# A change to a kernel

A Trainium2 kernel in Tile. Each change is traced through the code before it is run; then its result is given, and at the end why.

## The inputs

From the reference program:

~~~python
D_MODEL = 1024
BATCH = 1
SEQ = 512
DEPTH = 2
N_MIXERS = 4
N_MEM = 256
EPS = 1e-6
NEG = -1e30
D_FF = ((8 * D_MODEL // 3 + 255) // 256) * 256
POOL_WINDOWS = (2, 4, 8, 16)
POOL_GROUP = D_MODEL // len(POOL_WINDOWS)
NSA_HEADS = 16
NSA_KV_HEADS = 4
NSA_HEAD_DIM = D_MODEL // NSA_HEADS
NSA_CMP_BLOCK = 32
NSA_CMP_STRIDE = 16
NSA_SEL_BLOCK = 64
NSA_N_SELECT = 16
NSA_WINDOW = 512
NSA_CMP_HIDDEN = 4 * NSA_HEAD_DIM
NSA_Q_BLOCK = 64
NSA_KV_WIDTH = NSA_KV_HEADS * NSA_HEAD_DIM
NSA_FORCE = 1e4
NSA_IN_WIDTH = D_MODEL + 6 * NSA_KV_WIDTH + 3 * NSA_HEADS
GLA_HEADS = 4
GLA_DK = D_MODEL // 2 // GLA_HEADS
GLA_DV = D_MODEL // GLA_HEADS
GLA_GATE_RANK = 16
GLA_TAU = 16.0
GLA_CHUNK = 64
GLA_IN_WIDTH = 2 * GLA_HEADS * GLA_DK + 2 * GLA_HEADS * GLA_DV + GLA_GATE_RANK
CONV_WIDTH = 31
XATTN_HEADS = 4
XATTN_HEAD_DIM = D_MODEL // XATTN_HEADS
kernel_name = "hybrid_pool_nsa_gla_conv_macaron"
F32 = jnp.float32
~~~

The reference program's inputs, by name, type and shape:

~~~text
x: float32 [1, 512, 1024]
mem: float32 [1, 256, 1024]
ffn1_norm: float32 [2, 1024]
ffn1_w_in: float32 [2, 1024, 5632]
ffn1_w_out: float32 [2, 2816, 1024]
mix_norm: float32 [2, 1024]
xattn_norm: float32 [2, 1024]
mem_norm: float32 [2, 1024]
xattn_w_q: float32 [2, 1024, 1024]
xattn_w_kv: float32 [2, 1024, 2048]
xattn_w_o: float32 [2, 1024, 1024]
ffn2_norm: float32 [2, 1024]
ffn2_w_in: float32 [2, 1024, 5632]
ffn2_w_out: float32 [2, 2816, 1024]
pool_w: float32 [1, 4, 256, 256]
pool_b: float32 [1, 1024]
pool_scale: float32 [1, 1024]
nsa_w_in: float32 [1, 1024, 2608]
nsa_cmp_pos: float32 [1, 2, 32, 64]
nsa_cmp_w1: float32 [1, 2, 2048, 256]
nsa_cmp_w2: float32 [1, 2, 256, 64]
nsa_w_o: float32 [1, 1024, 1024]
gla_w_in: float32 [0, 1024, 3088]
gla_w_gate_up: float32 [0, 16, 512]
gla_b_gate: float32 [0, 512]
gla_norm: float32 [0, 256]
gla_w_o: float32 [0, 1024, 1024]
conv_w_in: float32 [0, 1024, 2048]
conv_b_in: float32 [0, 2048]
conv_dw: float32 [0, 31, 1024]
conv_b_dw: float32 [0, 1024]
conv_ln_g: float32 [0, 1024]
conv_ln_b: float32 [0, 1024]
conv_w_out: float32 [0, 1024, 1024]
conv_b_out: float32 [0, 1024]
final_norm: float32 [1024]
~~~

## The kernel

This version passes the check below. Parts that the changes do not touch are left out, as marked.

~~~python
import numpy as np
import concourse.bass as bass
import concourse.tile as tile
from concourse import mybir
from concourse.masks import make_identity, make_causal_mask
F32 = mybir.dt.float32
F32R = mybir.dt.float32r
BF16 = mybir.dt.bfloat16
AF = mybir.ActivationFunctionType
ALU = mybir.AluOpType
AX = mybir.AxisListType
P = 128
D = 1024
S = 512
NMEM = 256
DK = D // P
DFF = 2816
FK = DFF // P
NT = S // P
# ... lines 20 to 22 left out
POOL_WINDOWS = (2, 4, 8, 16)
XH = 4
XDH = D // XH
NG = 4
NR = 4
DH = 64
KVW = NG * DH
NCMP = 31
CB = 32
HID = 256
COL_KC = D
COL_VC = D + KVW
COL_KS = D + 2 * KVW
COL_VS = D + 3 * KVW
COL_KW = D + 4 * KVW
COL_VW = D + 5 * KVW
# ... lines 39 to 44 stand in the diff
    for k in range(k0, k1):
        for name, c0 in outs:
            yield (name, k * P, c0, P)
def segs_dense(outs, k0=0, k1=DK):
# ... lines 49 to 60 left out
def segs_memk(l, hd):
    yield from segs_dense(cols(f"xattn_w_kv/{l}", hd * XDH, 2))
# ... lines 63 to 65 left out
            yield (f"xattn_w_kv/{l}", k * P, D + half * 512, 512)
def segs_xattn(l):
    q, o = cols(f"xattn_w_q/{l}", 0, DK), cols(f"xattn_w_o/{l}", 0, DK)
    yield from segs_first(q[:4], 0, DK)
# ... lines 70 to 77 stand in the diff
W_NSA = "nsa_w_in/0"
def segs_nsa_v(br):
    for k in range(DK):
        yield (W_NSA, k * P, COL_VW if br else COL_VS, KVW + 48 * br)
# ... lines 82 to 87 left out
def segs_nsa_k(g):
    yield from segs_dense([("nsa_w_k", g * P)])
def segs_nsa_q(g, c):
    yield from segs_dense(cols(W_NSA, g * 256 + c * P, 1))
# ... lines 92 to 105 stand in the diff
    yield from segs_dense(cols(W_NSA, COL_KC, 2))
    yield from segs_dense(cols(W_NSA, COL_VC, 2))
    yield from segs_nsa_v(1)
    yield from segs_nsa_w1(0)
    yield from segs_nsa_k(0)
    yield from segs_nsa_q(0, 0)
    yield from segs_nsa_w2(0)
    yield from segs_nsa_w1(1)
    yield from segs_nsa_q(0, 1)
    yield from segs_nsa_w2(1)
    for g in range(NG):
# ... lines 117 to 120 left out
    yield from segs_dense(cols("nsa_w_o/0", 0, DK), 6, 8)
def all_segs():
    for l in range(DEPTH):
        yield from segs_ffn("ffn1", l)
# ... lines 125 to 133 stand in the diff
        yield from segs_ffn("ffn2", l)
def plan():
    tiles, cur, n, off = [], [], 0, 0
    for s in all_segs():
# ... lines 138 to 140 left out
            cur, n = [], 0
        cur.append(s)
        n += s[3]
    tiles.append((cur, off, n))
# ... lines 145 to 151 stand in the diff
        self.pos = 0
        self.raw, self.hl = [], []
        self.use_pool = False
    def load(self, n):
        while len(self.raw) < min(n, len(TILES)):
            _, off, w = TILES[len(self.raw)]
            r = self.raw_pool.tile([P, WT], F32, name="wraw")
# ... lines 159 to 161 left out
    def split(self, n):
        while len(self.hl) < min(n, len(TILES)):
            self.load(len(self.hl) + self.RAW)
            t = len(self.hl)
            w = TILES[t][2]
            self.hl.append(self.hl_pool.tile([P, 2, WT], F32R, name="whl"))
# ... lines 168 to 172 left out
    def low(self, t):
        w, hl = TILES[t][2], self.hl[t]
        eng = self.nc.gpsimd if self.use_pool and t % 2 else self.nc.vector
        eng.tensor_sub(hl[:, 1, :w], self.raw[t][:, :w], hl[:, 0, :w].bitcast(F32))
    def take(self, *seg):
# ... lines 178 to 180 left out
        if j == 0:
            self.split(t + self.AHEAD + 1)
        self.pos += 1
        c = sum(s[3] for s in segs[:j])
        hl = self.hl[t]
        return hl[:, 0, c:c + seg[3]], hl[:, 1, c:c + seg[3]]
class Kernel:
# ... lines 188 to 202 left out
    def bank(self, name="ps"):
        return self.psum.tile([P, 512], F32, name=name, tag="ps")
# ... lines 205 to 212 left out
    def run(self):
        tc, nc = self.tc, self.nc
        pool = tc.tile_pool
        with pool(name="const", bufs=1) as const, pool(name="tmps", bufs=5) as self.tmps, \
                pool(name="small", bufs=4) as self.small, pool(name="bc", bufs=1) as self.bc, \
                pool(name="xg", bufs=DK) as self.xgp, \
                pool(name="raw", bufs=Stream.RAW) as rawp, pool(name="hl", bufs=Stream.HL) as hlp, \
                pool(name="psum", bufs=8, space=bass.MemoryType.PSUM) as self.psum:
            self.const = const
            self.ws = Stream(nc, self.wts, rawp, hlp)
            self.identf = const.tile([P, P], F32, name="identf")
            make_identity(nc, self.identf)
            self.ones = const.tile([P, 1], F32, name="ones")
            nc.gpsimd.memset(self.ones, 1.0)
            self.eps = const.tile([P, 1], F32, name="eps")
            nc.gpsimd.memset(self.eps, EPS)
            warm = const.tile([P, 1], F32, name="warm")
            nc.scalar.activation(warm, self.eps, AF.Silu)
            self.vecsb = const.tile([P, len(VECS) * DK], F32, name="vecsb")
            nc.scalar.dma_start(self.vecsb, self.vecs)
            self.x = [const.tile([P, S], F32, name=f"x{k}") for k in range(DK)]
            self.xg = [None] * DK
            for k in range(DK):
# ... lines 236 to 248 stand in the diff
            self.ffn("ffn2", 1, None, final=True)
            assert self.ws.pos == len(self.ws.where)
    def b2(self, name, dtype=F32R):
        return self.att.tile([P, S], dtype, name=name, tag="b2", bufs=self.n_b2)
    def b4(self, name):
        return self.att.tile([P, 2, S], F32R, name=name, tag="b4", bufs=4)
    def b8(self, name):
        return self.att.tile([P, 4 * S], F32R, name=name, tag="b8", bufs=3)
    def pair(self, name):
        return self.b2(name), self.b2(name)
    def gained(self, k, g):
        nc = self.nc
        t = self.xgp.tile([P, 2, S], F32R, name="xg")
        gc = self.vec(g, k)
        nc.scalar.activation(t[:, 0, :], self.x[k], AF.Copy, scale=gc)
        nc.vector.scalar_tensor_tensor(t[:, 1, :], self.x[k], gc, t[:, 0, :].bitcast(F32),
                                       op0=ALU.mult, op1=ALU.subtract)
        self.xg[k] = (t[:, 0, :], t[:, 1, :])
    def squared(self, k, eng=None):
        nc = self.nc
        if k == 0:
            self.sqsum = self.bc.tile([P, S], F32, name="sqsum")
            nc.scalar.activation(self.sqsum, self.x[k], AF.Square)
        else:
            sq = self.tmp("sq")
            nc.scalar.activation(sq, self.x[k], AF.Square)
            (eng or nc.vector).tensor_add(self.sqsum, self.sqsum, sq)
    def stage_x(self, k, g, eng=None):
# ... lines 277 to 280 left out
        self.squared(k, eng)
    def rms_cols(self, sums, nt, tag):
        nc = self.nc
        ps = self.bank("psn")
        for i in range(nt):
            for j, sq in enumerate(sums):
                nc.tensor.matmul(ps[:, i:i + 1], sq[:, i * P:(i + 1) * P], self.ones, start=j == 0,
                                 stop=j == len(sums) - 1)
        sd = self.small.tile([P, nt], F32, name="sd")
        nc.scalar.activation(sd, ps[:, :nt], AF.Sqrt, bias=self.eps, scale=1.0 / D)
        rcol = self.small.tile([P, nt], F32, name="rcol" + tag, bufs=1 if tag else 2)
        nc.vector.reciprocal(rcol, sd)
        return rcol
    def spread(self, rcol, nt):
        pb = self.bank("psb")
        for i in range(nt):
            self.nc.tensor.transpose(pb[:, i * P:(i + 1) * P], rcol[:, i:i + 1].to_broadcast([P, P]), self.identf)
        return pb[:, :nt * P]
    def norm_a(self):
        self.rcol = self.rms_cols([self.sqsum], NT, "")
    def norm_b(self):
        self.rbc = self.bc.tile([P, S], F32, name="rbc")
        self.nc.scalar.copy(self.rbc, self.spread(self.rcol, NT))
    def first(self, pss, outs, xs, k0=0, k1=DK, hooks=None):
        for k in range(k0, k1):
            if hooks and k in hooks:
                hooks[k]()
            for ps, (name, c0) in zip(pss, outs):
                self.mm3(ps, self.ws.take(name, k * P, c0, P), xs[k], k == 0, k == DK - 1)
    def dense_steps(self, ps, out, xs, k0=0, k1=DK):
        for k in range(k0, k1):
            w = self.ws.take(out[0], k * P, out[1], P)
# ... lines 313 to 319 stand in the diff
    def ffn(self, f, l, gnext, opening=False, mid=(), final=False):
        nc = self.nc
        mid = iter(mid)
        with self.tc.tile_pool(name="ht", bufs=FK, reuse_waits="tile") as htp:
            hT = []
            def act(psg, psu):
                g, u = self.tmp("g"), self.tmp("u")
                nc.vector.tensor_mul(g, psg, self.rbc)
                nc.scalar.activation(g, g, AF.Silu)
                nc.vector.tensor_mul(u, psu, self.rbc)
                nc.vector.tensor_mul(u, u, g)
                h = htp.tile([P, 2, S], F32R, name="hT")
                self.split((h[:, 0, :], h[:, 1, :]), u)
                hT.append((h[:, 0, :], h[:, 1, :]))
            outs = ffn_outs(f, l)
            pss = [self.bank("psf") for _ in range(4)]
            if opening:
                for k in range(2):
                    self.gained(k, f"{f}_norm/{l}")
                    self.ws.split(k + 1)
                hooks = {k: lambda k=k: self.gained(k + 2, f"{f}_norm/{l}") for k in range(DK - 2)}
                self.first(pss, outs[:4], self.xg, hooks=hooks)
                for k in range(DK):
                    self.squared(k)
            else:
                self.first(pss, outs[:4], self.xg, hooks={3: self.norm_a, 5: self.norm_b})
                act(*pss[:2])
                act(*pss[2:])
            for i in range(2, FK):
                psg, psu = self.bank("psg"), self.bank("psu")
                self.dense(psg, outs[2 * i], self.xg)
                if opening and i == 2:
                    self.norm_a()
                self.dense(psu, outs[2 * i + 1], self.xg)
                if opening and i == 2:
                    self.norm_b()
# ... lines 356 to 358 left out
            for m, out in enumerate(cols(f"{f}_w_out/{l}", 0, DK)):
                ps = self.bank("psy")
                self.dense(ps, out, hT, 0, FK)
                nc.vector.scalar_tensor_tensor(self.x[m], ps, 0.5, self.x[m], op0=ALU.mult, op1=ALU.add)
                if final:
                    self.stage_out(m)
                else:
                    self.stage_x(m, gnext)
                next(mid, None)
    def stage_out(self, k):
# ... lines 369 to 376 left out
        y = self.xgp.tile([P, S], F32, name="y", tag="xg")
        nc.scalar.activation(y, self.x[k], AF.Copy, scale=self.vec("final_norm", k))
        self.y.append(y)
        if k == DK - 1:
            row = self.spread(self.rms_cols([self.sqsum, sq], NT, ""), NT)
            rbc = self.bc.tile([P, S], F32, name="rbc")
            nc.scalar.copy(rbc, row)
            for j in range(DK):
                if j % 4 == 3:
                    nc.gpsimd.tensor_mul(self.y[j], self.y[j], rbc)
# ... lines 387 to 390 left out
    def mem_prep(self, l):
        nc = self.nc
        self.mg = []
        for k2 in range(DK // 2):
# ... lines 395 to 397 left out
            for b in range(2):
                gc = self.vec(f"mem_norm/{l}", 2 * k2 + b)
                nc.scalar.activation(t[:, 0, b, :], m[:, b, :], AF.Copy, scale=gc)
                nc.vector.scalar_tensor_tensor(t[:, 1, b, :], m[:, b, :], gc, t[:, 0, b, :].bitcast(F32),
                                               op0=ALU.mult, op1=ALU.subtract)
# ... lines 403 to 419 left out
    def mem_k(self, l, hd):
        nc = self.nc
        if hd == 0:
            self.kT = []
        if hd % 2 == 0:
            self.kpair = [self.b4("kT").rearrange("p h (c n) -> p h c n", n=NMEM) for _ in range(2)]
# ... lines 426 to 436 stand in the diff
        for half in range(2):
            ps = [self.bank("psv") for _ in range(2)]
            for k in range(DK):
                wv = self.ws.take(f"xattn_w_kv/{l}", k * P, D + half * 512, 512)
# ... lines 441 to 473 stand in the diff
        nc.vector.scalar_tensor_tensor(t[1], p, gc, t[0].bitcast(F32), op0=ALU.mult, op1=ALU.subtract)
# ... lines 475 to 514 stand in the diff
    def xattn(self, l, gnext):
        nc = self.nc
        q, oT, prs, pTs = [None] * DK, [], {}, {}
        rq = self.small.tile([P, NT], F32, name="rq", bufs=2)
        def norm():
            self.norm_a()
            nc.vector.tensor_scalar(rq, self.rcol, XDH ** -0.5, None, op0=ALU.mult)
# ... lines 522 to 525 left out
        def proj(c):
            ps = self.bank("psq")
            self.dense(ps, qouts[c], self.xg)
            qsplit(c, ps)
        def scores(hd):
            pr = []
            sums = self.small.tile([P, NT], F32, name="sums")
            for i2 in range(2):
                ps = self.bank("pss").rearrange("p (b n) -> p b n", b=2)
                for b in range(2):
                    i = 2 * i2 + b
                    for dc in range(2):
                        a = tuple(t[:, i * P:(i + 1) * P] for t in q[2 * hd + dc])
                        self.mm3(ps[:, b, :], a, tuple(t[:, dc, :] for t in self.kT[hd]), dc == 0, dc == 1)
                mx = self.small.tile([P, 2], F32, name="mx")
                nc.vector.tensor_reduce(mx, ps, axis=AX.X, op=ALU.max)
                nm = self.small.tile([P, 2], F32, name="nm")
                nc.vector.scalar_tensor_tensor(nm, mx, -1.0, rq[:, 2 * i2:2 * i2 + 2], op0=ALU.mult, op1=ALU.mult)
                p2 = self.b2("prx", F32).rearrange("p (b n) -> p b n", b=2)
                for b in range(2):
                    i = 2 * i2 + b
                    nc.scalar.activation(p2[:, b, :], ps[:, b, :], AF.Exp, bias=nm[:, b:b + 1],
                                         scale=rq[:, i:i + 1], accum_out=sums[:, i:i + 1])
                    pr.append(p2[:, b, :])
            prs[hd] = pr, sums
        def normalised(hd):
            pr, sums = prs[hd]
            nc.vector.reciprocal(sums, sums)
            for i in range(NT):
                nc.gpsimd.tensor_scalar(pr[i], pr[i], sums[:, i:i + 1], 1.0, op0=ALU.mult, op1=ALU.mult)
        def transposed(hd):
            pr = prs[hd][0]
            pT = self.b8("pTx").rearrange("p (k l n) -> p k l n", k=2, l=2)
            for kb in range(2):
                ps = self.bank("pst")
                for i in range(NT):
                    nc.tensor.transpose(ps[:, i * P:(i + 1) * P], pr[i][:, kb * P:(kb + 1) * P], self.identf)
                self.split((pT[:, kb, 0, :], pT[:, kb, 1, :]), ps)
            pTs[hd] = pT
        def values(hd):
            pT = pTs[hd]
            for dc in range(2):
                ps = self.bank("pso")
                c0 = (hd % 2) * 256 + dc * P
                for kb in range(2):
                    self.mm3(ps, tuple(t[:, c0:c0 + P] for t in self.v[kb][hd // 2]),
                             (pT[:, kb, 0, :], pT[:, kb, 1, :]), kb == 0, kb == 1)
                t = self.pair("ox")
                self.split(t, ps)
                oT.append(t)
# ... lines 576 to 612 left out
    def nsa(self, gnext):
        nc, small, att = self.nc, self.small, self.att
        xg = self.xg
        self.ws.use_pool = True
        rq = att.tile([P, NT], F32, name="rqn")
        def norm():
# ... lines 619 to 626 left out
        for r in range(NR):
            m = maskc[r * CB:(r + 1) * CB, :]
            nc.gpsimd.affine_select(out=m, in_=m, compare_op=ALU.is_ge, fill=NEG, base=-(CB - 1),
                                    pattern=[[1, S]], channel_multiplier=-(CB // 2))
        anyv = att.tile([P, 1], F32, name="anyv")
        nc.gpsimd.memset(anyv, 1.0)
        nc.gpsimd.affine_select(out=anyv, in_=anyv, compare_op=ALU.is_ge, fill=0.0, base=-(CB - 1),
                                pattern=[[0, 1]], channel_multiplier=1)
        bmask = att.tile([P, NR], F32, name="bmask")
        nc.gpsimd.memset(bmask, 1.0)
        nc.gpsimd.affine_select(out=bmask, in_=bmask, compare_op=ALU.is_ge, fill=0.0, base=0,
                                pattern=[[-CB, NR]], channel_multiplier=1)
        nc.gpsimd.affine_select(out=bmask, in_=bmask, compare_op=ALU.is_ge, fill=0.0, base=CB - 1,
                                pattern=[[CB, NR]], channel_multiplier=-1)
        pos = att.tile([P, 2, 32], F32, name="pos")
        nc.sync.dma_start(pos, self.posd)
        gt = att.tile([P, NT, 48], F32, name="gates")
# ... lines 644 to 648 left out
        def vproj(br, hooks):
            n = KVW + 48 * br
            ps = [self.bank("psv") for _ in range(NT)]
            for k in range(DK):
                if k in hooks:
                    hooks[k]()
                wv = self.ws.take(W_NSA, k * P, COL_VW if br else COL_VS, n)
                for i in range(NT):
                    self.mm3(ps[i][:, :n], tuple(t[:, i * P:(i + 1) * P] for t in xg[k]), wv, k == 0, k == DK - 1)
            for i in range(NT):
                rc = self.rcol[:, i:i + 1]
                pv = ps[i][:, :KVW].rearrange("p (g d) -> p g d", g=NG)
                t = self.b2("nv").rearrange("p (g d) -> p g d", g=NG)
                vh, vl = t[:, :, :DH], t[:, :, DH:]
                nc.scalar.activation(vh, pv, AF.Copy, scale=rc)
                nc.vector.scalar_tensor_tensor(vl, pv, rc, vh.bitcast(F32), op0=ALU.mult, op1=ALU.subtract)
                if br:
                    nc.scalar.activation(gt[:, i, :], ps[i][:, KVW:n], AF.Sigmoid, scale=rc)
                v[br].append(t)
        def blocks(kv):
            kc = [self.b8("kc").rearrange("p (c n) -> p c n", c=16) for _ in range(2)]
            for pr in range(2):
                ps = self.bank("psc")
                self.dense(ps, (W_NSA, (COL_VC if kv else COL_KC) + pr * P), xg)
                kf = self.tmp("kf")
                nc.vector.tensor_mul(kf, ps, self.rbc)
                for b in range(2):
                    g = 2 * pr + b
                    blk = self.tmp("blk")
                    nc.gpsimd.memset(blk, 0.0)
                    blk3 = blk.rearrange("p (c n) -> p c n", n=CB)
                    half = slice(b * 64, (b + 1) * 64)
                    src = kf[half].rearrange("p (n c q) -> p q c n", q=2, c=8)
                    for q in range(2):
                        for n0 in range(2):
                            nc.vector.tensor_add(
                                blk3[q * 64:(q + 1) * 64, n0 * 8:(n0 + 1) * 8, :NCMP], src[:, q, :, n0:n0 + NCMP],
                                pos[half, kv, n0 * 16 + q:(n0 + 1) * 16:2][:, :, None].to_broadcast([64, 8, NCMP]))
                    self.split([t[:, :, g * CB:(g + 1) * CB] for t in kc], blk3)
            return kc
        def hidden(kv, kc):
            ps = self.bank("psh")
            for c in range(16):
                w1 = self.ws.take("nsa_cmp_w1", kv * 2048 + c * P, 0, HID)
                self.mm3(ps[:, :HID], [t[:, c, :] for t in kc], w1, c == 0, c == 15)
            hid = self.tmp("hid")
            nc.scalar.activation(hid[:, :HID], ps[:, :HID], AF.Gelu_apprx_tanh)
            return hid
        def hidden_t(hid):
            pt = self.bank("pst")
            for c in range(2):
                nc.tensor.transpose(pt[:, c * P:(c + 1) * P], hid[:, c * P:(c + 1) * P], self.identf)
            return pt[:, :HID]
        def w2(kv):
            return [self.ws.take("nsa_cmp_w2", kv * 256 + c * P, 0, P) for c in range(2)]
        def cmp_k_hidden(hid):
            hT = self.pair("hidT")
            self.split([t[:, :HID] for t in hT], hidden_t(hid))
            return hT
        def cmp_k(hT):
            ps = self.bank("psk")
            for c, w in enumerate(w2(0)):
                self.mm3(ps[:, :P], w, [t[:, c * P:(c + 1) * P] for t in hT], c == 0, c == 1)
            for g in range(NG):
                self.split([kcz[g][:, hl, ZC:ZC + CB] for hl in range(2)], ps[:, g * CB:(g + 1) * CB])
        vz = []
        def cmp_v_hidden(hid):
            hR = [self.b8("hR").rearrange("p (u m) -> p u m", m=P)[:, :2 * NG, :] for _ in range(2)]
            src = hidden_t(hid).rearrange("p (u n) -> p u n", n=CB)[:, :, None, :].to_broadcast([P, 2 * NG, NR, CB])
            self.split([t.rearrange("p u (r n) -> p u r n", n=CB) for t in hR], src)
            return hR
        def cmp_v(hR, w):
            w = [[t[:, None, :].to_broadcast([P, 2, P]) for t in wc] for wc in w]
            for g2 in range(2):
                ps = self.bank("psv").rearrange("p (g a n) -> p g a n", g=2, a=2)
                for b in range(2):
                    for c in range(2):
                        self.mm3(ps[:, b], [t[:, c * NG + 2 * g2 + b, :] for t in hR], w[c], c == 0, c == 1)
                for b in range(2):
                    vm = self.tmp("vm").rearrange("p (r d) -> p r d", r=NR * 2)[:, :NR, :]
                    nc.vector.tensor_mul(vm, ps[:, b, 0, None, :DH].to_broadcast([P, NR, DH]),
                                         bmask[:, :, None].to_broadcast([P, NR, DH]))
# ... lines 731 to 734 left out
        def kproj(g):
            ps = self.bank("psk")
            yield from self.dense_steps(ps, ("nsa_w_k", g * P), xg)
            kf = self.tmp("kf")
            nc.vector.tensor_mul(kf, ps, self.rbc)
            t = [self.b4("kst") for _ in range(2)]
            for br in range(2):
                src = kf[br * 64:(br + 1) * 64]
# ... lines 743 to 748 stand in the diff
                yield from self.dense_steps(ps, (W_NSA, g * 256 + c * P), xg)
                for b in range(2):
# ... lines 751 to 756 stand in the diff
                yield from self.dense_steps(ps, out, oT, k0, k1)
# ... lines 758 to 793 stand in the diff
            for r in range(NR):
                kk = kcz[g][:, :, ZC - r * CB:ZC - r * CB + P]
                for hl in range(2):
                    nc.tensor.matmul(ps, kk[:, hl], qst[g, r], start=False, stop=r == NR - 1 and hl == 1)
            t = self.tmp("sc")
            nc.scalar.copy(t, ps)
            return t
        def cmp_softmax(sc):
            ps = self.bank("psc")
            for i in range(NT):
                nc.tensor.transpose(ps[:, i * P:(i + 1) * P], sc[:, i * P:(i + 1) * P], self.identf)
            mx = small.tile([P, NT * NR], F32, name="mxc", bufs=2)
            p3 = ps.rearrange("p (u n) -> p u n", n=CB)
            nc.vector.tensor_reduce(mx, p3, axis=AX.X, op=ALU.max)
            t = self.tmp("pc")
            t3 = t.rearrange("p (u n) -> p u n", n=CB)
            nc.vector.tensor_sub(t3, p3, mx[:, :, None].to_broadcast([P, NT * NR, CB]))
            for i in range(NT):
                nc.scalar.activation(t[:, i * P:(i + 1) * P], t[:, i * P:(i + 1) * P], AF.Exp, scale=rq[:, i:i + 1])
            return t
        def cmp_normalised(g, t):
            t3 = t.rearrange("p (u n) -> p u n", n=CB)
            sm = small.tile([P, NT * NR], F32, name="smc", bufs=2)
            nc.vector.tensor_reduce(sm, t3, axis=AX.X, op=ALU.add)
            nc.vector.reciprocal(sm, sm)
            sm4 = sm.rearrange("p (i r) -> p i r", i=NT)
            nc.vector.tensor_mul(sm4, sm4, gt[:, :, g * 12:(g + 1) * 12:3])
            nc.vector.tensor_mul(t3, t3, sm[:, :, None].to_broadcast([P, NT * NR, CB]))
        def cmp_transposed(t):
            pt = self.bank("pst")
            for i in range(NT):
                nc.tensor.transpose(pt[:, i * P:(i + 1) * P], t[:, i * P:(i + 1) * P], self.identf)
            pT = self.pair("pTc")
            self.split(pT, pt)
            return pT
        def softmax(g, r, i):
            nk = (i + 1) * P
            if i < 2:
                both = self.bank("pss").rearrange("p (b n) -> p b n", b=2)
                ps = [both[:, 0], both[:, 1]]
                p2 = self.b2("pr", F32).rearrange("p (b n) -> p b n", b=2)
                pr = [p2[:, 0], p2[:, 1]]
            else:
                ps = [self.bank("pss") for _ in range(2)]
                pr = [self.b2("pr", F32) for _ in range(2)]
            mx = small.tile([P, 2], F32, name="mxn")
            sums = small.tile([P, 2], F32, name="smn")
# ... lines 841 to 852 left out
            nc.vector.tensor_scalar(mx, mx, rq[:, i:i + 1], -1.0, op0=ALU.mult, op1=ALU.mult)
            for br in range(2):
                nc.scalar.activation(pr[br][:, :nk], ps[br][:, :nk], AF.Exp, bias=mx[:, br:br + 1],
                                     scale=rq[:, i:i + 1], accum_out=sums[:, br:br + 1])
            return pr, sums
        def normalised(g, r, i, pr, sums):
            nk = (i + 1) * P
            h = g * NR + r
            nc.vector.reciprocal(sums, sums)
            for br in range(2):
                nc.gpsimd.tensor_scalar(pr[br][:, :nk], pr[br][:, :nk], sums[:, br:br + 1],
                                        gt[:, i, h * 3 + 1 + br:h * 3 + 2 + br], op0=ALU.mult, op1=ALU.mult)
        def transposed(i, pr, pT):
            for br in range(2):
                pt = self.bank("pst")
                for j in range(i + 1):
                    nc.tensor.transpose(pt[:, j * P:(j + 1) * P], pr[br][:, j * P:(j + 1) * P], self.identf)
                src = pt[:, :(i + 1) * P].rearrange("p (j n) -> p j n", n=P)
                c0 = (i % 2) * P
                self.split([pT[br][:, hl, :i + 1, c0:c0 + P] for hl in range(2)], src)
        def values(g, r, i2, pTc, pT, ps):
            c0 = i2 * 256
            for hl in range(2):
                nc.tensor.matmul(ps[:, c0:c0 + 256], vz[g][:, r, :], pTc[hl][:, c0:c0 + 256], start=hl == 0, stop=False)
            for br in range(2):
                for j in range(2 * i2 + 2):
                    for hl in range(2):
                        nc.tensor.matmul(ps[:, c0:c0 + 256], v[br][j][:, g, :], pT[br][:, hl, j, :],
                                         start=False, stop=br == 1 and j == 2 * i2 + 1 and hl == 1)
        of = [None]
        def output(g, r, ps):
            h = g * NR + r
            b = h % 2
            if b == 0:
                of[0] = self.tmp("of")
            lo = self.tmp("lo")
            nc.scalar.copy(lo[0:64], ps[64:P])
            nc.vector.tensor_add(of[0][b * 64:(b + 1) * 64], ps[0:64], lo[0:64])
            if b:
# ... lines 892 to 951 stand in the diff
def pack(inputs):
    mats = {}
    for n in ("ffn1_w_in", "ffn1_w_out", "ffn2_w_in", "ffn2_w_out", "xattn_w_q", "xattn_w_kv", "xattn_w_o",
              "nsa_w_in", "nsa_w_o"):
# ... lines 956 to 960 left out
    mats["nsa_w_k"] = np.concatenate([wk[:, c + g * DH:c + (g + 1) * DH] for g in range(NG) for c in (COL_KS, COL_KW)],
                                     axis=1)
    mats["nsa_cmp_w1"] = np.asarray(inputs["nsa_cmp_w1"])[0].reshape(2 * 2048, HID)
    w2 = np.asarray(inputs["nsa_cmp_w2"])[0].reshape(2 * HID, DH)
    mats["nsa_cmp_w2"] = np.concatenate([w2, w2], axis=1)
# ... lines 966 to 973 left out
    for i, v in enumerate(VECS):
        name, _, l = v.partition("/")
# ... lines 976 to 979 left out
    xT = np.asarray(inputs["x"])[0].reshape(S, DK, P).transpose(2, 1, 0)
# ... lines 981 to 983 left out
def kernel(**inputs):
# ... lines 985 to 990 left out
    out = nc.dram_tensor("out", (P, DK, S), F32, kind="ExternalOutput").ap()
# ... lines 992 to 995 left out
    return np.ascontiguousarray(o.transpose(2, 1, 0).reshape(1, S, D))
~~~

## The check

Each version is built for the chip and then run in the instruction-level simulator with its race detector on. The run must end, and the outputs must be finite and agree with the reference within bounds. A version can fail by a data race, a semaphore race, a deadlock, NaN or inf, wrong values, a read of memory that it has not written, or a refusal by the build. The simulator fills memory that was never written with NaN and refuses most reads of bytes that still belong to an earlier tile. Tile gives a tile its slot at its first write; tiles of one tag take their slots in the order in which the code first writes them, while other ready work may be reordered; a deadlock over slots is found when the kernel is built.

## Change 1, to the kernel above

~~~diff
--- before.py
+++ after.py
@@ -39,6 +39,9 @@
 COL_GT = D + 6 * KVW
 WT = 512
 LAG = 2
+FILL = ([0, 0, 4, 8, 12, 15, 16, 17, 18, 20, 22, 24, 24, 24, 24, 24],
+        [2, 4, 6, 8, 10, 12, 14, 16, 18, 21, 24, 26, 28, 32, 36, 40],
+        [2, 4, 6, 8, 10, 12, 14, 16, 18, 21, 24, 26, 28, 32, 36, 40])
 VECS = ["ffn1_norm/0", "ffn1_norm/1", "mix_norm/0", "mix_norm/1", "xattn_norm/0", "xattn_norm/1",
         "mem_norm/0", "mem_norm/1", "ffn2_norm/0", "ffn2_norm/1", "pool_b/0", "pool_scale/0", "final_norm"]
 def segs_first(outs, k0, k1):
@@ -70,8 +73,8 @@
     yield from segs_dense(q[4:])
     yield from segs_first(o[:4], 0, DK)
     yield from segs_dense(o[4:])
-def segs_pool(gs):
-    for g in gs:
+def segs_pool():
+    for g in range(4):
         for m in range(2):
             for k in range(2):
                 yield ("pool_w", g * 256 + k * P, m * P, P)
@@ -92,14 +95,13 @@
 def segs_nsa_fill(g):
     if g < NG - 1:
         yield from segs_nsa_k(g + 1)
+        yield from segs_nsa_q(g + 1, 0)
+        yield from segs_nsa_q(g + 1, 1)
     else:
         yield from segs_memk(1, 0)
     if g > 0:
         yield from segs_dense(cols("nsa_w_o/0", 0, DK), 2 * g - 2, 2 * g)
-    if g < NG - 1:
-        yield from segs_nsa_q(g + 1, 0)
-        yield from segs_nsa_q(g + 1, 1)
-    else:
+    if g == NG - 1:
         yield from segs_memk(1, 1)
 def segs_nsa():
     yield from segs_nsa_v(0)
@@ -125,9 +127,8 @@
         if l == 0:
             for hd in range(XH):
                 yield from segs_memk(0, hd)
-            yield from segs_pool((0, 1))
             yield from segs_memv(0)
-            yield from segs_pool((2, 3))
+            yield from segs_pool()
         else:
             yield from segs_nsa()
         yield from segs_xattn(l)
@@ -145,7 +146,7 @@
     return tiles, off + P * n
 TILES, WTOTAL = plan()
 class Stream:
-    RAW, HL, AHEAD = 5, 5, 3
+    RAW, HL, AHEAD = 4, 5, 3
     def __init__(self, nc, dram, raw_pool, hl_pool):
         self.nc, self.dram, self.raw_pool, self.hl_pool = nc, dram, raw_pool, hl_pool
         self.where = [(t, j) for t, (segs, _, _) in enumerate(TILES) for j in range(len(segs))]
@@ -236,13 +237,13 @@
                 nc.sync.dma_start(self.x[k], self.xT[:, k, :])
                 self.ws.load(min(k + 1, Stream.RAW))
             self.ffn("ffn1", 0, None, opening=True, mid=self.mem_prep(0))
-            self.n_b2 = 32
+            self.n_b2 = 28
             with pool(name="att0", bufs=1, reuse_waits="tile") as self.att:
                 self.mem_and_pool("xattn_norm/0")
                 self.xattn(0, "ffn2_norm/0")
             self.ffn("ffn2", 0, "ffn1_norm/1")
             self.ffn("ffn1", 1, "mix_norm/1")
-            self.n_b2 = 34
+            self.n_b2 = 35
             with pool(name="att1", bufs=1, reuse_waits="tile") as self.att:
                 self.nsa("xattn_norm/1")
                 self.xattn(1, "ffn2_norm/1")
@@ -313,7 +314,6 @@
             self.mm3(ps, w, xs[k], k == k0, k == k1 - 1)
             if k < k1 - 1:
                 yield
-        yield
     def dense(self, ps, out, xs, k0=0, k1=DK):
         for _ in self.dense_steps(ps, out, xs, k0, k1):
             pass
@@ -426,11 +426,14 @@
         ps = self.bank("psk")
         for c, out in enumerate(cols(f"xattn_w_kv/{l}", hd * XDH, 2)):
             yield from self.dense_steps(ps[:, c * NMEM:(c + 1) * NMEM], out, self.mg)
+            if c == 0:
+                yield
         kf = self.tmp("kf").rearrange("p (c n) -> p c n", n=NMEM)
         nc.vector.tensor_mul(kf, ps.rearrange("p (c n) -> p c n", n=NMEM),
                              self.mbc[:, None, :].to_broadcast([P, 2, NMEM]))
         self.kT.append(tuple(t[:, hd % 2] for t in self.kpair))
         self.split(self.kT[hd], kf)
+        yield
     def mem_v(self, l):
         nc = self.nc
         self.v = [[], []]
@@ -441,33 +444,40 @@
                 for kt in range(2):
                     a = tuple(t[:, kt * P:(kt + 1) * P] for t in self.mg[k])
                     self.mm3(ps[kt], a, wv, k == 0, k == DK - 1)
+                if k < DK - 1:
+                    yield
             for kt in range(2):
                 v = self.pair("v")
                 mc = self.mcol[:, kt:kt + 1]
                 nc.scalar.activation(v[0], ps[kt], AF.Copy, scale=mc)
                 nc.vector.scalar_tensor_tensor(v[1], ps[kt], mc, v[0].bitcast(F32), op0=ALU.mult, op1=ALU.subtract)
                 self.v[kt].append(v)
-    def pool_prep(self, k, rc):
+            yield
+    PAD = 16
+    def pool_sums(self, k):
         nc, att = self.nc, self.att
-        PAD = 16
-        W = PAD + S
+        W = self.PAD + S
         win = POOL_WINDOWS[k // 2]
         eng = nc.gpsimd if win > 4 else nc.vector
-        h = att.tile([P, W], F32, name="hp", bufs=3)
-        nc.gpsimd.memset(h[:, :PAD], 0.0)
-        eng.tensor_mul(h[:, PAD:], self.x[k], self.rbc)
+        h = att.tile([P, W], F32, name="hp", bufs=4)
+        nc.gpsimd.memset(h[:, :self.PAD], 0.0)
+        eng.tensor_mul(h[:, self.PAD:], self.x[k], self.rbc)
         s, d = h, 1
         while d < win:
-            s2 = att.tile([P, W], F32, name="hs", tag="b8", bufs=3)
+            s2 = att.tile([P, W], F32, name="hs", bufs=4) if win > 4 else self.b8("hn").bitcast(F32)[:, :W]
             lo = 2 * d - 1
             eng.tensor_add(s2[:, lo:], s[:, lo:], s[:, lo - d:W - d])
             s, d = s2, 2 * d
+        return h[:, self.PAD:], s[:, self.PAD:]
+    def pool_means(self, k, h, s, rc):
+        nc = self.nc
+        win = POOL_WINDOWS[k // 2]
         p = self.tmp("pp")
-        nc.vector.scalar_tensor_tensor(p, s[:, PAD:], 1.0 / win, h[:, PAD:], op0=ALU.mult, op1=ALU.subtract)
+        nc.vector.scalar_tensor_tensor(p, s, 1.0 / win, h, op0=ALU.mult, op1=ALU.subtract)
         n = win - 1
-        fx = self.small.tile([P, PAD], F32, name="fx")
-        nc.vector.tensor_mul(fx[:, :n], s[:, PAD:PAD + n], rc[:, :n])
-        nc.vector.tensor_sub(p[:, :n], fx[:, :n], h[:, PAD:PAD + n])
+        fx = self.small.tile([P, self.PAD], F32, name="fx")
+        nc.vector.tensor_mul(fx[:, :n], s[:, :n], rc[:, :n])
+        nc.vector.tensor_sub(p[:, :n], fx[:, :n], h[:, :n])
         t = self.pair("pm")
         gc = self.vec("mix_norm/0", k)
         nc.scalar.activation(t[0], p, AF.Copy, scale=gc)
@@ -475,40 +485,38 @@
         return t
     def mem_and_pool(self, gnext):
         nc = self.nc
-        self.ws.use_pool = False
-        rc = self.const.tile([P, 16], F32, name="rc")
-        nc.gpsimd.iota(rc, pattern=[[1, 16]], base=1, channel_multiplier=0, allow_small_or_imprecise_dtypes=True)
+        rc = self.const.tile([P, self.PAD], F32, name="rc")
+        nc.gpsimd.iota(rc, pattern=[[1, self.PAD]], base=1, channel_multiplier=0,
+                       allow_small_or_imprecise_dtypes=True)
         nc.vector.reciprocal(rc, rc)
         bs = self.const.tile([P, DK], F32, name="bs")
         nc.vector.tensor_mul(bs, self.vecs_of("pool_b/0"), self.vecs_of("pool_scale/0"))
-        prep = {}
+        sums, prep = {}, {}
+        def means(k):
+            prep[k] = self.pool_means(k, *sums.pop(k), rc)
+            nc.scalar.activation(self.x[k], self.x[k], AF.Identity, bias=bs[:, k:k + 1])
+        def near(k):
+            sums[k] = self.pool_sums(k)
+            means(k)
+        def far(k):
+            sums[k] = self.pool_sums(k)
+        hooks = {16: [self.norm_a], 22: [self.norm_b, lambda: far(4), lambda: far(5), lambda: near(0)],
+                 32: [lambda: near(1), lambda: far(6)], 42: [lambda: means(4), lambda: far(7)], 48: [lambda: near(2)],
+                 58: [lambda: means(5)], 65: [lambda: near(3)], 68: [lambda: means(6)], 73: [lambda: means(7)]}
+        steps = [self.mem_k(0, hd) for hd in range(XH)] + [self.mem_v(0)]
         n = 0
-        order = [0, 4, 1, 5, 2, 6, 3, 7]
-        for hd in range(XH):
-            for _ in self.mem_k(0, hd):
+        for st in steps:
+            for _ in st:
                 n += 1
-                if n == 16:
-                    self.norm_a()
-                elif n == 22:
-                    self.norm_b()
-                elif n >= 24 and n % 5 == 4 and order:
-                    k = order.pop(0)
-                    prep[k] = self.pool_prep(k, rc)
-        for k in order:
-            prep[k] = self.pool_prep(k, rc)
-        self.pool_mixer((0, 1), prep, bs, gnext)
-        self.mem_v(0)
-        self.pool_mixer((2, 3), prep, bs, gnext)
-    def pool_mixer(self, gs, prep, bs, gnext):
-        nc = self.nc
-        for g in gs:
+                for fn in hooks.get(n, ()):
+                    fn()
+        for g in range(4):
             for m in range(2):
                 ps = self.bank("psp")
                 for k in range(2):
                     w = self.ws.take("pool_w", g * 256 + k * P, m * P, P)
                     self.mm3(ps, w, prep[2 * g + k], k == 0, k == 1)
                 c = 2 * g + m
-                nc.scalar.activation(self.x[c], self.x[c], AF.Identity, bias=bs[:, c:c + 1])
                 nc.vector.scalar_tensor_tensor(self.x[c], ps, self.vec("pool_scale/0", c), self.x[c],
                                                op0=ALU.mult, op1=ALU.add)
                 self.stage_x(c, gnext, nc.gpsimd if c < 6 else None)
@@ -743,6 +751,7 @@
                 for r0 in (0, 64):
                     self.split([a[r0:r0 + 64, br, :] for a in t], src)
             kst[g] = t
+            yield
         def qproj(g, cs=(0, 1)):
             for c in cs:
                 ps = self.bank("psq")
@@ -751,6 +760,7 @@
                     t = self.b2("qst")
                     self.split((t[b * 64:(b + 1) * 64], t[(1 - b) * 64:(2 - b) * 64]), ps[b * 64:(b + 1) * 64])
                     qst[g, 2 * c + b] = t
+                yield
         def wo(k0, k1, last):
             for m, out in enumerate(cols("nsa_w_o/0", 0, DK)):
                 ps = self.bank("psy")
@@ -758,36 +768,19 @@
                 nc.vector.tensor_add(self.x[m], self.x[m], ps)
                 if last:
                     self.stage_x(m, gnext)
+                yield
         def fill(g):
             if g < NG - 1:
                 yield from kproj(g + 1)
+                yield from qproj(g + 1)
             else:
                 for _ in self.mem_prep(1):
                     pass
                 yield from self.mem_k(1, 0)
             if g > 0:
                 yield from wo(2 * g - 2, 2 * g, False)
-            if g < NG - 1:
-                yield from qproj(g + 1)
-            else:
+            if g == NG - 1:
                 yield from self.mem_k(1, 1)
-        vproj(0, {3: norm, 6: self.norm_b})
-        kc = blocks(0)
-        kc2 = blocks(1)
-        vproj(1, {})
-        nc.vector.tensor_mul(gt[:, 0, 0:48:3], gt[:, 0, 0:48:3], anyv.to_broadcast([P, 16]))
-        hid = hidden(0, kc)
-        for _ in kproj(0):
-            pass
-        hT = cmp_k_hidden(hid)
-        for _ in qproj(0, (0,)):
-            pass
-        cmp_k(hT)
-        hid = hidden(1, kc2)
-        for _ in qproj(0, (1,)):
-            pass
-        w2v = w2(1)
-        hR = cmp_v_hidden(hid)
         def cmp_scores(g):
             ps = self.bank("psc")
             nc.tensor.matmul(ps, identb, maskc, start=True, stop=False)
@@ -892,60 +885,96 @@
                 oT[h // 2] = self.pair("oT")
                 self.split(oT[h // 2], of[0])
         units = [(g, r, i) for g in range(NG) for r in range(NR) for i in range(NT)]
-        pr, pTc, pso = {}, {}, {}
+        pr, pTc, pso, pT, cmps = {}, {}, {}, [], {}
+        def begin(u):
+            if 0 <= u - 1 < len(units):
+                normalised(*units[u - 1], *pr[u - 1])
+            if u < len(units):
+                pr[u] = softmax(*units[u])
+        def before(u):
+            g, r, i = units[u - LAG]
+            transposed(i, pr.pop(u - LAG)[0], pT[i // 2])
+        def after(u):
+            g, r, i = units[u - LAG]
+            if i == 0:
+                pso[g, r] = self.bank("pso")
+            halves = {1: () if u - LAG == 1 else (0,), 3: (0, 1) if u - LAG == 3 else (1,)}.get(i, ())
+            for i2 in halves:
+                values(g, r, i2, pTc[g], pT[i2], pso[g, r])
+            if i == NT - 1:
+                output(g, r, pso[g, r])
+        def cmp_step(g, n):
+            if n == 0:
+                cmps[g] = cmp_scores(g)
+            elif n == 1:
+                cmps[g] = cmp_softmax(cmps[g])
+            elif n == 2:
+                cmp_normalised(g, cmps[g])
+            elif n == 3:
+                pTc[g] = cmp_transposed(cmps[g])
+        vproj(0, {3: norm, 6: self.norm_b})
+        kc = blocks(0)
+        kc2 = blocks(1)
+        vproj(1, {})
+        nc.vector.tensor_mul(gt[:, 0, 0:48:3], gt[:, 0, 0:48:3], anyv.to_broadcast([P, 16]))
+        hid = hidden(0, kc)
+        for _ in kproj(0):
+            pass
+        hT = cmp_k_hidden(hid)
+        for _ in qproj(0, (0,)):
+            pass
+        cmp_k(hT)
+        begin(0)
+        hid = hidden(1, kc2)
+        begin(1)
+        for _ in qproj(0, (1,)):
+            pass
+        w2v = w2(1)
+        hR = cmp_v_hidden(hid)
         t = self.b8("pT0").rearrange("p (b l j n) -> p b l j n", b=2, l=2, j=2)
-        pT = [[t[:, 0], t[:, 1]],
-              [self.b8("pT1").rearrange("p (l j n) -> p l j n", l=2, j=NT) for _ in range(2)]]
+        pT += [[t[:, 0], t[:, 1]],
+               [self.b8("pT1").rearrange("p (l j n) -> p l j n", l=2, j=NT) for _ in range(2)]]
         for i2 in range(2):
             for br in range(2):
                 nc.gpsimd.memset(pT[i2][br][:, :, 2 * i2 + 1, :P].bitcast(F32), 0.0)
-        def before(u):
-            if 0 <= u - LAG < len(units):
-                g, r, i = units[u - LAG]
-                transposed(i, pr.pop(u - LAG)[0], pT[i // 2])
-            if 0 <= u - 1 < len(units):
-                normalised(*units[u - 1], *pr[u - 1])
-        def after(u):
-            if 0 <= u - LAG < len(units):
-                g, r, i = units[u - LAG]
-                if i == 0:
-                    pso[g, r] = self.bank("pso")
-                if i % 2 == 1:
-                    values(g, r, i // 2, pTc[g], pT[i // 2], pso[g, r])
-                if i == NT - 1:
-                    output(g, r, pso[g, r])
         for u, (g, r, i) in enumerate(units):
             j = r * NT + i
             if j == 0:
                 steps = fill(g)
                 n_fill = sum(1 for _ in segs_nsa_fill(g))
-            before(u)
-            pr[u] = softmax(g, r, i)
-            if j == 0:
-                tc_ = cmp_scores(g)
-            elif j == 1:
-                tc_ = cmp_softmax(tc_)
-                if g == 0:
+                done = 0
+            if u >= LAG:
+                before(u)
+            if u > 1:
+                begin(u)
+            if g == 0 and 2 <= u < 6:
+                cmp_step(0, u - 2)
+                if u == 3:
                     cmp_v(hR, w2v)
-            elif j == 2:
-                cmp_normalised(g, tc_)
-            elif j == 3:
-                pTc[g] = cmp_transposed(tc_)
-            for _ in range((j + 1) * n_fill // 16 - j * n_fill // 16):
+            if g < NG - 1 and j >= 12:
+                cmp_step(g + 1, j - 12)
+            upto = n_fill * (j + 1) // 16
+            if g < NG - 1:
+                upto = FILL[g][j]
+            for _ in range(upto - done):
                 next(steps)
+            done = upto
             if j == 15:
                 for _ in steps:
                     pass
-            after(u)
+            if u >= LAG:
+                after(u)
         steps = (s for hd in (2, 3) for s in self.mem_k(1, hd))
         for u in range(len(units), len(units) + LAG):
             before(u)
+            begin(u)
             for _ in range(32 // LAG):
                 next(steps)
             after(u)
         for _ in steps:
             pass
-        self.mem_v(1)
+        for _ in self.mem_v(1):
+            pass
         self.ws.use_pool = False
         for _ in wo(6, 8, True):
             pass
~~~

### Trace

**1. The hunks, in order.**
- FILL: three 16-entry fill targets.
- `segs_pool`, `all_segs`: the four pool groups now follow `segs_memv(0)`.
- `segs_nsa_fill`: both `segs_nsa_q` calls move ahead of the `nsa_w_o` segments.
- RAW goes 5→4; n_b2 goes 32→28 (att0) and 34→35 (att1).
- `dense_steps` loses its last yield; `mem_k`, `mem_v`, `kproj`, `qproj` and `wo` gain yields.
- `pool_prep` splits into `pool_sums` and `pool_means`: hp bufs 4, hs its own tag with 4, "hn" in b8.
- `mem_and_pool`: hooks by step number; the bias add moves into `means`.
- nsa driver: `begin(0)` and `begin(1)` run early, the next group's cmp steps run at j=12..15, and values for unit 1 wait until unit 3.

**2. Weight order.** Does each `take` meet its segment?
- att0: steps are four `mem_k`, then `mem_v(0)`, then `pool_w`; the segments are in that order.
- Preamble: hidden(0), kproj(0), qproj (0,), w2 inside cmp_k, hidden(1), qproj (1,), w2(1). This matches w1(0), k(0), q(0,0), w2(0), w1(1), q(0,1), w2(1). `begin` takes no weight.
- fill(g<3): kproj, qproj, wo, as in the segments. fill(3): mem_k(1,0), wo(4,6), mem_k(1,1), also as listed.

Lines 117 to 120 are left out, but the tail's take order is unchanged.

**3. Yield counts.** Could `next(steps)` raise StopIteration?
- dense_steps over 8 yields 7, so kproj and each qproj pass yield 8. wo yields 1+1 for each of 8 columns, 16. mem_k yields 7+1+7+1=16.
- fill(0) gives 24 = FILL[0][15]. fill(1) and fill(2) give 40. fill(3) gives 48 = n_fill at j=15.
- The tail has 32 yields and draws 16 twice.

Every draw has a yield.

**4. Hooks.** mem_k gives 64 and mem_v 2×(7+1)=16, total 80. The largest key is 73, so all fire. `norm_b` stands before `far(4)` in key 22, so rbc is written first. Each `means(k)` follows its sums (4: 22 and 42; 5: 22 and 58; 6: 32 and 68; 7: 42 and 73). The Identity on x[k] comes after `pool_sums(k)` has read it, and that dependency is tracked. All eight preps exist before the mixer, so x gets one bias add, as before.

**5. Pool buffers.**
- hp: 4, 5 and 0, then 1 and 6, then 7 after means(4), then 2, then 3. At most four are live.
- hs: far(4) makes 3 tiles and keeps 1; so does far(5). far(6) makes 4 with two free slots, and each step needs only source and destination. It leaves 4, 5 and 6 held; means(4) frees one before far(7), which again has two.
- hn: at most two b8 tiles for win 4, of three slots. `self.b8("hn").bitcast(F32)` is called on a whole tile; `t[0].bitcast(F32)` on a pair tile already does that.
- Columns: step d=2 writes from 3 and reads from 1, and the d=1 tile was written from 1. The results are read from 16. No unwritten byte is read.

**6. n_b2=28 in att0.** pm takes 16 and v takes 8, total 24. In xattn, v 8 + q 16 + prx 2 = 26; a second head's prx makes 28 even if no q is released yet, and scores(0) releases four. ox replaces q released by scores. Lines 576 to 612, the order of calls, are left out; on the printed bodies 28 suffices.

**7. Space.** att0: b2 −8192, RAW −2048, hp +2112, hs 4×2112=8448; net +320 bytes per partition. att1: +2048−2048=0. The full totals cannot be formed from printed lines. The growth is small, and att1, with 35 b2 tiles, gates, pos and further tiles, does not grow.

**8. RAW=4.** `self.load(len(self.hl) + self.RAW)` for tile t loads through t+3. Raw t+3 needs a slot freed by one of t−1 to t+2, and the `low` of t−1 does not depend on it. The removed `use_pool = False` was redundant: the constructor sets False, and nsa comes later.

**9. First units.** begin(0) and begin(1) are units (0,0,0) and (0,0,1): they need kst[0] and qst[0,0], written by kproj(0) and qproj(0,(0,)) before them. At u=2, `before` transposes unit 0, normalised in begin(1). cmp_scores(0) at u=2 has all four qst. cmp_v comes at u=3, and cmp_transposed writes pTc[0] at u=5. Does values run earlier? At u=3, unit 1 gives `() if u - LAG == 1`. At u=5, unit 3 gives (0, 1), after pTc[0] and vz. pT[0] is still units 0 and 1, since unit 4 is transposed at u=6. Each half starts its own group in turn; clearing the bank's bits does not change the finished first half's data, as the Trainium skill's PSUM page says.

**10. b8 cycle?** Slots: three. hR takes two, pT0 one, and the two pT1 tiles first written by `nc.gpsimd.memset(pT[i2][br]...` need hR released, by cmp_v at u=3. Now PE transposes of unit 1 stand before cmp_v and need normalised(1) on Pool, written after those memsets. In strict code order this closes: memset → cmp_v → transpose → normalised(1) → memset. Does it hold? normalised(1) first-writes no tile and is independent of the memset, so it is ready work that can be put ahead. The code already leans on this: kc and kc2 need four b8 tiles from three slots, so kc2's second tile waits for hidden(0), while weights for vproj(1) and hidden(0) are split later in the code. Transposes of units 0 and 1 write only pT0, which has its slot; unit 2, into pT1, comes at u=4. Only the order within b8 is fixed, and cmp_v writes no b8 tile. No cycle remains.

**11. Later groups.** At j=12 of g=0, FILL[0][11]=24 steps are done, so qst[1,*] is complete. For g=1, FILL[1][11]=26≥24. pTc[g+1] is written at j=15 as a new pair under its own key, so the old group's last values keep pTc[g]. wo(0,2) in g=1 begins past step 24, at j=11; oT[1] was written at j=1. In g=3 wo starts past step 16, at j=5; oT[5] is written at j=1.

**12. b2, b4, tmps and PSUM in nsa.** b2 near j=15 of g=1: nv 8, qst 1+4, pTc 4, oT 4+2, vz 3, kcz 1, pr about 5, so about 32 of 35. PSUM: one fill bank, pso, and short-lived banks, within 8; pso is first written only when its values run.

**13. Tail.** u=64 and 65 transpose units 62 and 63; begin(64) normalises 63 and begin(65) does nothing. `mem_v(1)` is drained by a loop, so its takes happen before wo(6,8).

**14. Weighing.** No fault was followed to an end. The riskiest place is the pT1 memset waiting on the later cmp_v. It is closed by `pT[i // 2]` keeping units 0 and 1 off pT1, and by normalised(1) being free to go ahead of the memset. Second is n_b2=28 against an unseen xattn order. The forecast is a pass, with a slot deadlock as the remaining risk.

Verdict before the run: it passes the check (chance of passing: 83 in 100).

### Result

The version passed the check.

## Why change 1 passed

A near version deadlocked:

~~~text
DeadlockException: Deadlock detected!
Tile hp_3216 (needed by I-3217, InstMemset from kernel.py::463) is waiting for a slot of tag 'hp' (without tag= or offset=, a tile's tag is its name) of pool 'att0' (bufs=4); all of that tag's slots are held by hp_2913, hp_2996, hp_3065, hp_3103.
Tile hs_3108 (needed by I-3109, InstTensorTensor from kernel.py::469) is waiting for a slot of tag 'hs' (without tag= or offset=, a tile's tag is its name) of pool 'att0' (bufs=4); all of that tag's slots are held by hs_2920, hs_3005, hs_3074, hs_3106.
[cut]
~~~

From that version to this one:

~~~diff
--- before.py
+++ after.py
@@ -465,5 +465,5 @@
         s, d = h, 1
         while d < win:
-            s2 = att.tile([P, W], F32, name="hs", bufs=4)
+            s2 = att.tile([P, W], F32, name="hs", bufs=4) if win > 4 else self.b8("hn").bitcast(F32)[:, :W]
             lo = 2 * d - 1
             eng.tensor_add(s2[:, lo:], s[:, lo:], s[:, lo - d:W - d])
~~~

The easiest place to break is the running-sum slots in `pool_sums`, because tile 2's sums start while earlier far sums wait for `means`. In this version `if win > 4 else self.b8("hn")` keeps tiles 0 to 3 out of tag hs. Tile 2 (window 4) needs two "hn" tiles, and b8 has three slots.

The near version put every sum in hs. The offsets in the message's names fit the code, so the match is likely: hs_2920 is the third sum of a window-8 tile (5), hs_3005 and hs_3074 the fourth sums of window-16 tiles (6 and 7), and hs_3106 the first sum of tile 2, at hook 48. Its second sum, hs_3108, finds all four slots held, and hs_3106 stays held until hs_3108 is written.

The next release of hs is `means(5)`, at hook 58. It cannot go ahead: it first-writes "fx" and "pm" (tag b2) tiles, which must follow those of tile 2's `pool_means`, and that needs hs_3108. The rule, tiles of one tag first written in code order, is in the check's statement. hp_3216, likely tile 3's, is stuck behind the same cycle.

Here far tiles alone use hs: at far(7), 5 and 6 are held and two slots alternate through its four sums.

On a chip. No chip run of this version is shown, and a pass in the simulator leaves that open.

The trace in hindsight. Step 5 decided it: its hp, hs and hn counts recompute correctly, and the split into hn is what keeps near(2) from waiting on hs. It did not say why `means(5)` could not simply run early, and step 14 ranked the pT1 memset above this place.

One false statement, step 10: "Only the order within b8 is fixed". Every tag's first writes are ordered; `cmp_v` also takes "psv" banks of tag ps and a `vm` temporary. The conclusion survives, since no earlier bank there waits on pT1.

Step 6 left the xattn call order open, and step 12 assumed `tmp` uses one tag and "pr about 5"; the pass shows that no slot deadlock arises there in the build.

To carry over. When work on shared slots is split into an early half and a late half, list the slots still held at each later first write, and check whether the releasing step itself first-writes tiles of a tag queued behind the waiter.
